# A change to a kernel

A Trainium2 kernel in raw Bass. Each change is traced through the code before it is run; then its result is given, and at the end why.

## The inputs

From the reference program:

~~~python
D_MODEL = 1024
BATCH = 1
SEQ = 2048
DEPTH = 1
CHUNK = 64
NORM_EPS = 1e-6
POOL_WIDTH = D_MODEL // 4
POOL_WINDOWS = (2, 4, 8, 16)
POOL_GROUPS = len(POOL_WINDOWS)
POOL_GROUP_DIM = POOL_WIDTH // POOL_GROUPS
ATTN_HEAD_DIM = 64
ATTN_HEADS = D_MODEL // 256
ATTN_V_DIM = 2 * ATTN_HEAD_DIM
ATTN_QK_WIDTH = ATTN_HEADS * 2 * ATTN_HEAD_DIM
ATTN_V_WIDTH = ATTN_HEADS * ATTN_V_DIM
ROPE_THETA = 10000.0
Q_BLOCK = 128
SSM_WIDTH = D_MODEL // 4
SSM_GROUP_DIM = 16
SSM_GROUPS = SSM_WIDTH // SSM_GROUP_DIM
SSM_STATE = 64
DT_MIN = 0.001
DT_MAX = 0.1
IN_WIDTH = POOL_WIDTH + 2 * ATTN_QK_WIDTH + ATTN_V_WIDTH + SSM_WIDTH
N_BRANCHES = 3
MOE_GROUPS = 4
EXPERTS_PER_GROUP = 8
N_EXPERTS = MOE_GROUPS * EXPERTS_PER_GROUP
TOP_K_EXPERT = 2
EXPERT_FF = 512
MOE_BLOCK = 128
kernel_name = "hybrid_chunk_causal_pool_diffattn_s5_hmoe"
~~~

The reference program's inputs, by name, type and shape:

~~~text
x: float32 [1, 2048, 1024]
c: float32 [1, 1024]
positions: int32 [1, 2048]
ada_w: float32 [1, 1024, 6144]
ada_b: float32 [1, 6144]
norm1_g: float32 [1, 1024]
w_in: float32 [1, 1024, 2048]
pool_w: float32 [1, 4, 64, 64]
pool_scale: float32 [1, 256]
q_norm_g: float32 [1, 64]
k_norm_g: float32 [1, 64]
lambda_q1: float32 [1, 64]
lambda_k1: float32 [1, 64]
lambda_q2: float32 [1, 64]
lambda_k2: float32 [1, 64]
subln_g: float32 [1, 128]
lam_re: float32 [1, 16, 64]
lam_im: float32 [1, 16, 64]
log_dt: float32 [1, 16]
b_re: float32 [1, 16, 64, 16]
b_im: float32 [1, 16, 64, 16]
c_re: float32 [1, 16, 16, 64]
c_im: float32 [1, 16, 16, 64]
d_skip: float32 [1, 256]
glu_w: float32 [1, 256, 256]
glu_b: float32 [1, 256]
proj_a: float32 [1, 256, 1024]
proj_b: float32 [1, 512, 1024]
proj_c: float32 [1, 256, 1024]
gate_w: float32 [1, 1024, 3072]
gate_b: float32 [1, 3072]
w_out: float32 [1, 1024, 1024]
norm2_g: float32 [1, 1024]
router_g_w: float32 [1, 1024, 4]
router_g_b: float32 [1, 4]
router_e_w: float32 [1, 1024, 32]
router_e_b: float32 [1, 32]
moe_w1: float32 [1, 32, 1024, 512]
moe_w3: float32 [1, 32, 1024, 512]
moe_w2: float32 [1, 32, 512, 1024]
~~~

## The kernel

This version passes the check below. Parts that the changes do not touch are left out, as marked.

~~~python
import math
from contextlib import ExitStack
import numpy as np
import concourse.bass as bass
from concourse import mybir
F32 = mybir.dt.float32
F32R = mybir.dt.float32r
I32 = mybir.dt.int32
U32 = mybir.dt.uint32
ALU = mybir.AluOpType
ACT = mybir.ActivationFunctionType
AX = mybir.AxisListType.X
P = 128
T = 2048
D = 1024
KD = D // P
# ... lines 17 to 72 left out
        self.eng, self.sem, self.n = eng, sem, 0
# ... lines 74 to 78 left out
class Stage:
    def __init__(self, nc, name):
        self.nc, self.name, self.ctx, self.sems = nc, name, ExitStack(), []
# ... lines 82 to 85 left out
    def sb(self, name, shape, dt=F32):
        return self.ctx.enter_context(self.nc.sbuf_tensor(f"{self.name}_{name}", shape, dt))
    def ps(self, name, shape):
        return self.ctx.enter_context(self.nc.psum_tensor(f"{self.name}_{name}", shape, F32))
    def sem(self, name):
        s = self.ctx.enter_context(self.nc.semaphore(f"{self.name}_{name}"))
        self.sems.append(s)
        return s
    def kept_sem(self, name):
        s = self.nc.semaphore(f"{self.name}_{name}")
        KEPT.append(s)
        return s.__enter__()
# ... lines 98 to 104 left out
def wrap_angle(nc, link, ang, tmp):
    parts, rest = [], 2 * math.pi
# ... lines 107 to 118 left out
def gate_plan():
    wanted = [7] * 4 + [5] * 4 + [3] * 8
    first, last = KD, 2 * KD
    slots, placed, owed = [], first, 0
    total = 12 * KD
    for i in range(NT):
        n = i // 4 + 2
        row = []
        for j in range(n):
            owed += wanted[i] / n
            room = KD - placed % KD
# ... lines 130 to 137 left out
def stage_attention(nc, g, h_hi, h_lo, late_hi, late_lo, wt):
    RING = 3
# ... lines 140 to 143 left out
    for row in slots:
# ... lines 145 to 153 left out
    with Stage(nc, "att") as s:
# ... lines 155 to 158 left out
        S = s.sb("S", [P, RING, 2, T])
# ... lines 160 to 163 left out
        raw, w_hi, w_lo = wt["raw"], wt["w_hi"], wt["w_lo"]
# ... lines 165 to 168 left out
        mx = s.sb("mx", [P, RING, 2, 4])
# ... lines 170 to 172 left out
        ss = s.sb("ss", [P, NT])
        bank = [s.ps(f"bank{i}", [P, 512]) for i in range(8)]
# ... lines 175 to 180 left out
        with nc.Block() as block:
            @block.sync
            def _(sp):
# ... lines 184 to 203 left out
                for h in range(HEADS):
                    for u in range(NU):
# ... lines 206 to 213 left out
                        if u == NU - 1:
                            y_hi, y_lo = S[:, (NT * h + NT - 1) % RING, 0, :], S[:, (NT * h + NT - 1) % RING, 1, :]
# ... lines 216 to 230 left out
            def _(pe):
# ... lines 232 to 265 left out
                def gate(gn):
# ... lines 267 to 290 left out
                for h in range(HEADS):
# ... lines 292 to 301 left out
                    for i in range(NT):
                        ahead = list(range(first_pair[i + 2], first_pair[i + 3])) if i + 2 < NT else []
# ... lines 304 to 425 left out
            def _(dve):
# ... lines 427 to 485 left out
                for h in range(HEADS):
                    for i in range(NT):
# ... lines 488 to 493 left out
                        ahead = list(range(first_pair[i + 2], first_pair[i + 3])) if i + 2 < NT else []
# ... lines 495 to 527 left out
    return {"raw": wt["raw"], "w_hi": wt["w_hi"] + [sb("gw_hi2", [P, KD, P], F32R, ctx)],
            "w_lo": wt["w_lo"] + [sb("gw_lo2", [P, KD, P], F32R, ctx)],
            "out": sb("gate_out", [P, 2, 512], ctx=ctx),
            "gb": gate_bias}
class GateFill:
    def __init__(self, nc, g, sems, tiles, h_hi, h_lo, c0, count, ring, last=False, crossed=False):
        self.nc, self.g, self.tiles, self.h_hi, self.h_lo = nc, g, tiles, h_hi, h_lo
        self.c0, self.count, self.ring, self.last = c0, count, ring, last
        self.bank = [sems.ps("gate_bank0", [P, 512]), sems.ps("gate_bank1", [P, 512])]
        self.raw_ready, self.w_high, self.w_split = sems.sem("raw_ready"), sems.sem("w_high"), sems.sem("w_split")
# ... lines 538 to 547 left out
        sp.dma_start(self.tiles["raw"][:], src[:, :, bass.ds((self.c0 + j) * P, P)]).then_inc(self.raw_ready, 16)
# ... lines 549 to 553 left out
    def store(self, sp, u, load=True):
# ... lines 555 to 559 left out
        sp.dma_start(self.g["gateT"][bass.ds(self.c0 + j, 1), :, at].rearrange("a p n -> p (a n)"),
                     self.tiles["out"][:, u % 2, :]).then_inc(self.stored[u % 2], 16)
    def wait_all(self, sp):
        sp.wait_ge(self.raw_ready, 16 * self.loads)
        for b in range(2):
            sp.wait_ge(self.stored[b], 16 * self.count)
    def higher(self, act, j):
        if self.last and j + 1 >= self.count:
            return
        if j >= 1:
            act.wait_ge(self.raw_ready, 16 * j)
# ... lines 571 to 573 left out
        self.nc.scalar.copy(self.tiles["w_hi"][b][:].rearrange("p k n -> p (k n)"),
                            self.tiles["raw"][:].rearrange("p k n -> p (k n)")).then_inc(self.w_high, 1)
    def lower(self, pool, j):
        pool.wait_ge(self.w_high, j + 1)
        b = (self.ring + j + 1) % 3
        self.nc.gpsimd.tensor_tensor(self.tiles["w_lo"][b][:].rearrange("p k n -> p (k n)"), self.tiles["raw"][:].rearrange("p k n -> p (k n)"),
                                     self.tiles["w_hi"][b][:].rearrange("p k n -> p (k n)").bitcast(F32), ALU.subtract).then_inc(self.w_split, 1)
    def out(self, act, u):
# ... lines 582 to 584 left out
        self.nc.scalar.activation(self.tiles["out"][:, u % 2, :], self.bank[u % 2][:], ACT.Identity,
                                  bias=self.tiles["gb"][:, self.c0 + self.unit(u)[0]:self.c0 + self.unit(u)[0] + 1]).then_inc(self.placed, 1)
        if u % 2 == 1 and u // 2 + 1 < self.count:
            self.higher(act, u // 2 + 1)
    def group(self, pe, n):
# ... lines 590 to 593 left out
        if k == 0 and j >= 1:
            pe.wait_ge(self.w_split, j)
# ... lines 596 to 602 left out
def stage_pool(nc, g, uc, tiles, h_hi, h_lo):
    with Stage(nc, "pooling") as s:
# ... lines 605 to 610 left out
        first = s.sb("first", [P, 2, 16])
        bank = [s.ps(f"bank{i}", [P, 512]) for i in range(6)]
# ... lines 613 to 615 left out
        y_high, y_split, y_stored = s.sem("y_high"), s.sem("y_split"), s.sem("y_stored")
        h_ready = s.sem("h_ready")
        fill = GateFill(nc, g, s, tiles, h_hi, h_lo, 0, 3, 0, crossed=True)
        with nc.Block() as block:
            @block.sync
            def _(sp):
                sp.dma_start(ua[:, 0, :], g["zT"][0]).then_inc(u_ready[0], 16)
                sp.dma_start(h_hi[1][:].bitcast(F32), g["late_hi"][:, :, 512:1024]).then_inc(h_ready, 16)
                sp.dma_start(h_lo[1][:].bitcast(F32), g["late_lo"][:, :, 512:1024]).then_inc(h_ready, 16)
# ... lines 625 to 631 left out
                for c in range(2):
                    sp.dma_start(uc[:, c, :], g["zT"][C0 // P + c]).then_inc(c_ready, 16)
# ... lines 634 to 636 left out
                for n in range(8):
# ... lines 638 to 642 left out
                    sp.dma_start(g["y_hi"][:, c, at], ya_hi[:, c, at].bitcast(F32)).then_inc(y_stored, 16)
                    sp.dma_start(g["y_lo"][:, c, at], ya_lo[:, c, at].bitcast(F32)).then_inc(y_stored, 16)
# ... lines 645 to 647 left out
                sp.wait_ge(y_stored, 256)
# ... lines 649 to 688 left out
            def _(dve):
# ... lines 690 to 711 left out
                for n in range(8):
                    c, tb = n // TB, n % TB
                    at = slice(tb * 512, (tb + 1) * 512)
# ... lines 715 to 721 stand in the diff
        UY = s.sb("UY", [P, 2, GROUPS, SL * 16])
        B1, B2 = s.sb("B1", [P, GROUPS, 16]), s.sb("B2", [P, GROUPS, 16])
# ... lines 724 to 730 left out
        pw = s.sb("pw", [P, 2, SL + 1, GROUPS])
        prev = s.sb("prev", [P, 2, GROUPS, SL])
# ... lines 733 to 740 stand in the diff
        c1 = s.sb("c1", [P, GU, 16])
        M1 = s.sb("M1", [P, GU, P])
        TT = s.sb("TT", [P, GU, P])
        X = s.sb("X", [P, GU, SC + 1])
        RJ, R, ucp, U = (ycT[:].rearrange("p a n -> p (a n)")[:, i * 1024:(i + 1) * 1024] for i in range(4))
# ... lines 746 to 751 left out
        bank = [s.ps(f"bank{i}", [P, 512]) for i in range(6)]
        names = ("small dve_done act_done exped exped2 wrapped sined turned placed c_turned ready "
                 "e_ready u_copied u_turned u_placed m_turned m_placed k_summed k_placed v_summed v_placed "
# ... lines 755 to 766 stand in the diff
                for j, n in enumerate(("lam_re", "lam_im")):
                    for r in range(2):
                        sp.dma_start(lam[:, j, r * 64:(r + 1) * 64], g[n][0]).then_inc(q["small"], 16)
                sp.dma_start(dt[:], g["log_dt"].broadcast_to([P, GROUPS])).then_inc(q["small"], 16)
# ... lines 771 to 777 left out
                cols(nc, sp, dcol[:, 0, :], g["d_skip"], 2, q["small"])
                cols(nc, sp, dcol[:, 1, :], g["glu_b"], 2, q["small"])
                sp.dma_start(glu[:], g["glu_w"][0].rearrange("(k p) n -> p k n", p=P)).then_inc(q["small"], 16)
                for u in range(8):
                    fill.store(sp, u)
# ... lines 783 to 790 stand in the diff
                    sp.wait_ge(q["y_split"], n + 1)
                    sp.dma_start(g["y_hi"][:, 6 + c, at], yc_hi[:, n % 2, :].bitcast(F32)).then_inc(y_stored[n % 2], 16)
# ... lines 793 to 798 stand in the diff
                for b in range(2):
                    sp.wait_ge(y_stored[b], 128)
# ... lines 801 to 805 left out
            def _(pe):
# ... lines 807 to 885 left out
                for n, (hc, f, i0) in enumerate(units):
                    if n >= 4:
                        pe.wait_ge(q["skipped"], n - 3)
# ... lines 889 to 897 left out
                for n in range(8):
# ... lines 899 to 905 left out
                    mm.then_inc(q["opened"], 1)
# ... lines 907 to 1147 left out
    return {"raw": sb("w_raw", [P, KD, P]),
            "w_hi": [sb(f"w_hi{b}", [P, KD, P], F32R) for b in range(2)],
            "w_lo": [sb(f"w_lo{b}", [P, KD, P], F32R) for b in range(2)]}
def stage_project(nc, g, rooms, h_hi, h_lo, wt):
# ... lines 1152 to 1163 left out
    raw, w_hi, w_lo = wt["raw"], wt["w_hi"], wt["w_lo"]
# ... lines 1165 to 1174 left out
    with Stage(nc, "project") as s:
# ... lines 1176 to 1188 left out
        sq = s.sb("sq", [P, D])
        brow = sq[0:1, :]
        cexp, bcol, n1 = s.sb("cexp", [P, KD]), s.sb("bcol", [P, 2 * KD]), s.sb("n1", [P, KD])
        col, ss = s.sb("col", [P, 2 * KD]), s.sb("ss", [P, NT])
        bank = [s.ps(f"bank{i}", [P, 512]) for i in range(8)]
# ... lines 1194 to 1203 left out
        def at512(tb):
            return slice(tb % 2 * 512, tb % 2 * 512 + 512)
        with nc.Block() as block:
# ... lines 1207 to 1326 left out
            def _(pe):
# ... lines 1328 to 1330 left out
                def row(r):
# ... lines 1332 to 1390 left out
            def _(act):
# ... lines 1392 to 1460 left out
                for j, name in enumerate(("lambda_q1", "lambda_k1", "lambda_q2", "lambda_k2")):
                    act.dma_start(g["att_lq"][:, j], g[name].broadcast_to([P, DH])).then_inc(q["later"], 16)
# ... lines 1463 to 1485 left out
            def _(dve):
                link = Chain(dve, q["dve_done"])
                ccol = g["ccol"]
                def split(c):
                    dve.wait_ge(q["w_high"], c + 1)
                    nc.vector.tensor_tensor(w_lo[c % 2][:].rearrange("p k n -> p (k n)"), raw[:].rearrange("p k n -> p (k n)"),
                                            w_hi[c % 2][:].rearrange("p k n -> p (k n)").bitcast(F32), ALU.subtract).then_inc(q["w_split"], 1)
                def add(k):
                    dve.wait_ge(early_ready[k % AR], 16 * (k // AR + 1))
                    if k == 0:
                        nc.vector.tensor_scalar(sums, early[0], ccol[:, 0:1], None, ALU.mult).then_inc(f["added"], 1)
                    else:
                        dve.wait_ge(f["added"], k)
                        nc.vector.scalar_tensor_tensor(sums, early[k % AR], ccol[:, k:k + 1], sums, ALU.mult, ALU.add).then_inc(f["added"], 1)
                def scale(i):
                    dve.wait_ge(f["rooted"], i + 1)
                    nc.vector.reciprocal(ss[:, i:i + 1], ss[:, i:i + 1]).then_inc(f["reduced"], 1)
                    if on_dve(i):
                        dve.wait_ge(f["reduced"], i + 1)
                        nc.vector.tensor_scalar(x[:, i % XR, :], x[:, i % XR, :], ss[:, i:i + 1], None, ALU.mult).then_inc(f["scaled_dve"], 1)
# ... lines 1506 to 1582 left out
                for n in range(2 * TB - 2, NU + 2):
# ... lines 1584 to 1600 left out
                    if 1 <= n <= NU and not is_z[n - 1]:
                        norm(n - 1)
# ... lines 1603 to 1609 stand in the diff
    ks = [(0, 2), (2, 4), (6, 2)]
    projs = [(g[n][0], k0) for n, (k0, kn) in zip(("proj_a", "proj_b", "proj_c"), ks) for _ in range(kn)]
    gateT = g["gateT"].rearrange("(b k) p n -> p k b n", b=3)
    x_t = g["x"][0].rearrange("(t p) n -> p t n", p=P)
# ... lines 1614 to 1627 stand in the diff
        mix_stored = [s.sem("mix_stored0"), s.sem("mix_stored1")]
        def at512(n):
            return slice(n * 512, (n + 1) * 512)
        def load_piece(sp, n):
            nh, k = (n % PIECES) // KD, n % KD
            if n < PIECES:
                w, k0 = projs[k]
                src = w[(k - k0) * P:(k - k0 + 1) * P, at512(nh)]
            else:
                src = g["w_out"][0][k * P:(k + 1) * P, at512(nh)]
            sp.dma_start(raw[:, n % RAW, :], src).then_inc(raw_ready[n % RAW], 16)
        def load_group(sp, b, hi, lo, tb):
            sp.dma_start(y_hi[b][:].bitcast(F32), hi[:, :, at512(tb)]).then_inc(y_ready[b], 16)
            sp.dma_start(y_lo[b][:].bitcast(F32), lo[:, :, at512(tb)]).then_inc(y_ready[b], 16)
        def load_slice(sp, b, hi, lo, tb, k, sem):
            sp.dma_start(y_hi[b][:, k, :].bitcast(F32), hi[:, k, at512(tb)]).then_inc(sem, 16)
            sp.dma_start(y_lo[b][:, k, :].bitcast(F32), lo[:, k, at512(tb)]).then_inc(sem, 16)
        def slices(m):
            j = m % KD - (1 if m < KD else 0)
            return range(8 * j // 6, 8 * (j + 1) // 6) if 0 <= j < 6 else range(0)
        def later(m):
# ... lines 1649 to 1655 stand in the diff
            dve.wait_ge(q["w_high"], n + 1)
# ... lines 1657 to 1663 stand in the diff
        names = ("small zeroed readied dve_done summed added squared rooted scaled shifted turned placed routed moved returned logged x1_made rows_ready shifted_logits diffed exped")
        q.update({n: s.sem(n) for n in names.split()})
        x_ready = [s.sem(f"x_ready{i}") for i in range(RX)]
# ... lines 1667 to 1682 stand in the diff
                eng.wait_ge(mix_stored[b], 32 * (NU // 2))
        with nc.Block() as block:
            @block.sync
# ... lines 1686 to 1692 stand in the diff
                    sp.dma_start(g["mix_hi"][:, j, at512(tb)], mx_hi[:, m % 2, :].bitcast(F32)).then_inc(mix_stored[m % 2], 16)
# ... lines 1694 to 1706 stand in the diff
                for m in range(NU):
                    tb = m // KD
# ... lines 1709 to 1713 left out
                    for k in slices(m):
                        if tb + 1 < TB:
                            load_slice(sp, (tb + 1) % 2, g["y_hi"], g["y_lo"], tb + 1, k, y_ready[(tb + 1) % 2])
                        else:
                            load_slice(sp, 0, g["mix_hi"], g["mix_lo"], 0, k, y_ready[0])
                    if tb == 1:
                        n = PIECES + m % KD
                        sp.wait_ge(q["w_split"], n - RAW + 1)
                        load_piece(sp, n)
                    if m >= NU - 3:
                        i = m - NU + 3
                        if i < 2:
                            load_x(i)
                        sp.dma_start(rows[:, i, :], g["rows"][i:i + 1, :].broadcast_to([P, D])).then_inc(q["rows_ready"], 16)
                    if m >= 1:
                        store_mix(m - 1)
                    if m + 3 < NU:
                        sp.wait_ge(q["mixed"], m + 1)
                        load_gates(m + 3)
                store_mix(NU - 1)
                for n in range(PIECES + RAW, 2 * PIECES):
                    sp.wait_ge(q["w_split"], n - RAW + 1)
                    load_piece(sp, n)
# ... lines 1737 to 1740 left out
                sp.dma_start(wr[:, :, 0:4], g["router_g_w"][0].rearrange("(k p) n -> p k n", p=P)).then_inc(q["small"], 16)
                sp.dma_start(r["rb"][:, 0:4], g["router_g_b"].broadcast_to([P, 4])).then_inc(q["small"], 16)
                sp.dma_start(r["rb"][:, 4:36], g["router_e_b"].broadcast_to([P, 32])).then_inc(q["small"], 16)
                sp.dma_start(wr[:, :, 4:36], g["router_e_w"][0].rearrange("(k p) n -> p k n", p=P)).then_inc(q["small"], 16)
                load_x(2)
                for i in range(NT):
                    sp.wait_ge(q["x1_made"], i + 1)
                    sp.dma_start(x1_t[:, i, :], x[:, i % RX, :]).then_inc(x1_stored[i % RX], 16)
                    sp.wait_ge(q["shifted"], i + 1)
                    sp.dma_start(h2_t[:, i, :], h2[:, i % 2, :]).then_inc(h2_stored[i % 2], 16)
                    if 1 <= i < NT - 2:
                        sp.wait_ge(x1_stored[(i - 1) % RX], 16 * ((i - 1) // RX + 1))
# ... lines 1753 to 1756 left out
                for i in range(RX):
                    sp.wait_ge(x1_stored[i], 16 * len(range(i, NT, RX)))
# ... lines 1759 to 1761 left out
            def _(pe):
                for m in range(NU):
# ... lines 1764 to 1767 left out
                    if m >= 2:
                        pe.wait_ge(q["multiplied"], 3 * (m - 1))
# ... lines 1770 to 1777 stand in the diff
                            pe.matmul(to[:], w_hi[:, k, at], y_hi[b][:, k, :], start=k == k0, stop=False)
                            pe.matmul(to[:], w_hi[:, k, at], y_lo[b][:, k, :], start=False, stop=False)
                            mm = pe.matmul(to[:], w_lo[:, k, at], y_hi[b][:, k, :], start=False, stop=k == k0 + kn - 1)
                        mm.then_inc(q["merged"], 1)
                def product(i, nh):
                    b = (i // 4) % 2
                    if i % 4 == 0 and nh == 0:
                        pe.wait_ge(y_ready[b], 512 + 32 * (i // 8 + b))
                    if i >= 2:
                        pe.wait_ge(q["added"], 2 * (i - 2) + nh + 1)
                    own = slice((i % 4) * P, (i % 4 + 1) * P)
                    to = bank[(i % 2) * 2 + nh]
                    if i < 2:
                        pe.wait_ge(q["multiplied"], 3 * NU - 5 + 2 * i + nh)
                    for k in range(KD):
                        if i == 0:
                            pe.wait_ge(q["w_split"], PIECES + nh * KD + k + 1)
# ... lines 1795 to 1798 left out
                def turn(i):
                    pe.wait_ge(q["shifted"], i + 1)
# ... lines 1801 to 1807 left out
                def route(i):
# ... lines 1809 to 1815 left out
                    mm.then_inc(q["routed"], 1)
                def back(i):
# ... lines 1818 to 1820 left out
                    pe.transpose(bank[7][:, 0:36], lt[:, i % 2, :], const(g, "ident")[0:36, 0:36]).then_inc(q["returned"], 1)
                for i in range(2):
                    for nh in range(2):
                        product(i, nh)
# ... lines 1825 to 1834 left out
                    if 1 <= i <= NT:
                        back(i - 1)
# ... lines 1837 to 1844 stand in the diff
                open_gates(1)
                for m in range(NU):
# ... lines 1847 to 1849 left out
                    nc.scalar.copy(mx_hi[:, m % 2, :], mx[:, m % 2, :]).then_inc(q["mix_high"], 1)
# ... lines 1851 to 1865 left out
                for i in range(NT + 2):
                    if i < NT:
# ... lines 1868 to 1870 left out
                        nc.scalar.activation(sq[:], x[:, i % RX, :], ACT.Square, accum_out=ss[:, i:i + 1]).then_inc(q["squared"], 1)
                        act.wait_ge(q["squared"], i + 1)
                        nc.scalar.activation(ss[:, i:i + 1], ss[:, i:i + 1], ACT.Sqrt, scale=1.0 / D, bias=eps[:]).then_inc(q["rooted"], 1)
                    if 1 <= i <= NT:
                        j = i - 1
                        for half in range(2):
                            act.wait_ge(q["turned"], 2 * j + half + 1)
                            if j >= 2:
                                act.wait_ge(q["routed"], j - 1)
                            nc.scalar.copy(h2T[:, j % 2, half * 4:half * 4 + 4, :], bank[4 + half][:].rearrange("p (a n) -> p a n", n=P)).then_inc(q["placed"], 1)
                        act.wait_ge(q["routed"], j + 1)
                        if j >= 2:
                            act.wait_ge(q["returned"], j - 1)
                        nc.scalar.copy(lt[:, j % 2, :], bank[6][0:36, (j % 2) * P:(j % 2 + 1) * P]).then_inc(q["moved"], 1)
                    if i >= 2:
                        j = i - 2
                        act.wait_ge(q["returned"], j + 1)
                        nc.scalar.copy(lg[:, j, :], bank[7][:, 0:36]).then_inc(q["logged"], 1)
# ... lines 1889 to 1893 left out
            def _(dve):
                def low(m):
                    dve.wait_ge(q["mix_high"], m + 1)
                    nc.vector.tensor_tensor(mx_lo[:, m % 2, :], mx[:, m % 2, :], mx_hi[:, m % 2, :].bitcast(F32),
                                            ALU.subtract).then_inc(q["mix_split"], 1)
# ... lines 1899 to 1905 stand in the diff
                        dve.wait_ge(q["mix_split"], m - 1)
                    dve.wait_ge(q["merged"], 3 * m + 1)
                    nc.vector.tensor_tensor(to, gate[0], ps[0], ALU.mult).then_inc(q["multiplied"], 1)
                    dve.wait_ge(q["merged"], 3 * m + 2)
                    nc.vector.tensor_tensor(gate[1], gate[1], ps[1], ALU.mult).then_inc(q["multiplied"], 1)
# ... lines 1911 to 1913 left out
                    nc.vector.tensor_tensor(gate[1], to, gate[1], ALU.add)
                    dve.wait_ge(q["merged"], 3 * m + 3)
                    nc.vector.tensor_tensor(gate[2], gate[2], ps[2], ALU.mult).then_inc(q["multiplied"], 1)
                    dve.wait_ge(q["multiplied"], 3 * m + 3)
                    nc.vector.tensor_tensor(to, gate[1], gate[2], ALU.add).then_inc(q["mixed"], 1)
                    for n in later(m):
                        piece_low(dve, n)
                    if m > NU - 4:
                        for n in range(2):
                            piece_low(dve, PIECES + 2 * (m - 1 - NU + 4) + n)
                low(NU - 1)
                for n in range(2):
                    piece_low(dve, PIECES + 6 + n)
                link = Chain(dve, q["dve_done"])
                nc.vector.memset(eps[:], EPS).then_inc(q["readied"], 1)
                for n in range(PIECES + KD, 2 * PIECES):
                    piece_low(dve, n)
                def add(i):
                    dve.wait_ge(x_ready[i % RX], 16 * (i // RX + 1))
                    for nh in range(2):
                        dve.wait_ge(q["summed"], 2 * i + nh + 1)
                        if i >= 1:
                            dve.wait_ge(q["x1_made"], i)
                        nc.vector.tensor_tensor(t[:, at512(nh)], bank[(i % 2) * 2 + nh][:], rows[:, 0, at512(nh)], ALU.mult).then_inc(q["added"], 1)
                    dve.wait_ge(q["added"], 2 * i + 2)
                    nc.vector.tensor_tensor(x[:, i % RX, :], x[:, i % RX, :], t[:], ALU.add).then_inc(q["x1_made"], 1)
                def scale(i):
                    dve.wait_ge(q["rooted"], i + 1)
                    link(nc.vector.reciprocal(ss[:, i:i + 1], ss[:, i:i + 1]))
                    if i >= 2:
                        dve.wait_ge(q["turned"], 2 * (i - 1))
                        dve.wait_ge(h2_stored[i % 2], 16 * (i // 2))
                    nc.vector.scalar_tensor_tensor(h2[:, i % 2, :], x[:, i % RX, :], ss[:, i:i + 1], rows[:, 2, :], ALU.mult, ALU.mult).then_inc(q["scaled"], 1)
                tt, ts = nc.vector.tensor_tensor, nc.vector.tensor_scalar
                part = lambda at, n, last: r["routes"][:, at:at + n].rearrange("p (t e) -> p t e", e=last)
                all_cand, all_em, all_top = part(2080, 16, 4), part(2112, 128, NE), part(2240, 32, 8)
                all_at, ef, all_best = part(2272, 32, 8).bitcast(U32), part(2304, 8, 4), r["routes"][:, 2312:2316]
                groups = [(0, 4), (4, 8), (8, 12), (12, 14), (14, 16)]
                def over(a, n):
                    return a.unsqueeze(2).broadcast_to([P, a.shape[1], n])
                def route_group(c):
# ... lines 1955 to 1960 left out
                    link(tt(lg[:, own], lg[:, own], r["rb"][:].unsqueeze(1).broadcast_to([P, n, 36]), ALU.add))
                    gl, el = lg[:, own, 0:4], lg[:, own, 4:36]
# ... lines 1963 to 1971 left out
                    link(tt(em.rearrange("p t (a b) -> p t a b", b=8), el.rearrange("p t (a b) -> p t a b", b=8),
                            cand.unsqueeze(3).broadcast_to([P, n, 4, 8]), ALU.add))
                def route_choice(c):
# ... lines 1975 to 1980 left out
                    for a in range(2):
                        link(nc.vector.tensor_copy(ef[:, a, :n], top_at[:, :, a]))
                        link(tt(r["hot"][a][:, own], const(g, "iota").unsqueeze(1).broadcast_to([P, n, NE]), over(ef[:, a, :n], NE), ALU.is_equal))
                    link(tt(r["picked"][:, own], r["hot"][0][:, own], r["hot"][1][:, own], ALU.add))
                    for i in range(*groups[c]):
                        link(tt(r["before"][:, i + 1, :], r["before"][:, i, :], r["picked"][:, i, :], ALU.add))
                    dve.wait_ge(q["diffed"], c + 1)
                first_done(dve)
                dve.wait_ge(q["rows_ready"], 48)
                for i in range(NT):
                    add(i)
                    scale(i)
                    if i in (6, 10, 14):
# ... lines 1994 to 2000 left out
            def _(pool):
                first_done(pool)
                nc.gpsimd.memset(wr[:], 0.0).then_inc(q["zeroed"], 1)
                pool.wait_ge(q["rows_ready"], 48)
                for i in range(NT):
                    pool.wait_ge(q["scaled"], i + 1)
                    nc.gpsimd.tensor_tensor(h2[:, i % 2, :], h2[:, i % 2, :], rows[:, 1, :], ALU.add).then_inc(q["shifted"], 1)
        s.end()
def stage_moe(nc, g, r, lg):
    w1, w3 = (g[n][0].rearrange("e (k p) n -> e p k n", p=P) for n in ("moe_w1", "moe_w3"))
    w2 = g["moe_w2"][0].rearrange("e (k p) n -> e p k n", p=P)
# ... lines 2012 to 2014 left out
    NBK, LAST = NB_OUT, 4
    R, PW, P13, P2, KS = 5, 1024, 8, 2, 2
    PP = P13 + P2
    h2 = g["h2"]
    with Stage(nc, "moe") as s:
        y = s.sb("y", [P, D])
        hm = s.sb("hm", [P, FF])
        x = s.sb("x", [P, D])
# ... lines 2023 to 2028 left out
        row = s.sb("row", [P, D])
# ... lines 2030 to 2035 left out
        rest, tokens_f = s.sb("rest", [P, NBK]), s.sb("tokens_f", [P, NBK])
        next_tok, spare_row = s.sb("next_tok", [P, NT]), s.sb("spare_row", [P, 1])
        room = [SLOT]
# ... lines 2039 to 2046 left out
        O, M, before = r["hot"], r["picked"], r["before"]
# ... lines 2048 to 2062 left out
        x_ready = s.kept_sem("x_ready")
        acc_added = s.kept_sem("acc_added")
        rows_in, rows_out = s.kept_sem("rows_in"), s.kept_sem("rows_out")
# ... lines 2066 to 2073 left out
        def raw(at, p):
            return W[:, bass.ds(at + p * PW, PW)]
        def raw_2(at, k, first=0, n=PW):
            return W[:, bass.ds(at + (W2_AT + k * PW + first), n)]
        def slot(p, first=False):
            return p % R if first else (p + P13) % R
        with nc.Block() as block:
            @block.sync
            def _(sp):
# ... lines 2083 to 2107 left out
                sp.dma_start(row[:], g["rows"][3:4, :].broadcast_to([P, D])).then_inc(q["row_ready"], 16)
# ... lines 2109 to 2216 left out
            def _(act):
# ... lines 2218 to 2235 left out
                def gate(b, first=False):
# ... lines 2237 to 2257 left out
                def turn(b, last=False, final=False):
# ... lines 2259 to 2262 left out
                    if last:
                        act.wait_ge(q["acc_done"], 1)
                        for n in range(4):
                            rows = slice(n * (T // 4), (n + 1) * (T // 4))
# ... lines 2267 to 2285 left out
            def _(dve):
# ... lines 2287 to 2391 left out
                tt(slot_row[:], rest[:], tokens_f[:], ALU.add).then_inc(q["slots_made"], 1)
# ... lines 2393 to 2509 left out
def program(nc, g):
    g["rows"] = nc.dram_tensor("rows", (4, D), F32, kind="Internal").ap()
# ... lines 2512 to 2518 left out
    g["gateT"] = nc.dram_tensor("gateT", (3 * KD, P, T), F32, kind="Internal").ap()
    g["h2"] = nc.dram_tensor("h2", (T, D), F32, kind="Internal").ap()
    g["acc"] = nc.dram_tensor("acc", (T + P, D), F32, kind="Internal").ap()
    with ExitStack() as keep:
        def sb(name, shape, dt=F32, ctx=keep):
            return ctx.enter_context(nc.sbuf_tensor(name, shape, dt))
# ... lines 2525 to 2529 left out
        with nc.sbuf_tensor("early0", [P, KD * D], F32) as early0:
# ... lines 2531 to 2533 left out
        with ExitStack() as halves:
            h_hi = [sb("h_hi0", [P, KD, T // 2], F32R, halves),
                    shared[:].rearrange("p a k n -> p (a k n)").rearrange("p (k n) -> p k n", k=KD)]
            h_lo = sb("h_lo0", [P, KD, T // 2], F32R, halves)
            with nc.sbuf_tensor("early1", [P, KD * D], F32) as early1:
                pass
            with nc.sbuf_tensor("h_lo1", [P, KD, T // 2], F32R) as h_lo1:
                weight_room.enter_context(nc.sbuf_tensor("right_line", [P, 88], F32, side="right"))
                g["att_lq"] = weight_room.enter_context(nc.sbuf_tensor("att_lq", [P, 4, DH], F32, side="right"))
                wt = weight_tiles(lambda name, shape, dt=F32: weight_room.enter_context(nc.sbuf_tensor(name, shape, dt, side="right")))
                stage_project(nc, g, [early0, early1], h_hi, [h_lo, h_lo1], wt)
            stage_attention(nc, g, h_hi[0], h_lo, late_hi, late_lo, wt)
        with ExitStack() as mixers:
            h_hi = [late_hi, sb("late1_hi", [P, KD, 512], F32R, mixers)]
            h_lo = [late_lo, sb("late1_lo", [P, KD, 512], F32R, mixers)]
            uc = sb("uc", [P, 2, T], ctx=mixers)
# ... lines 2550 to 2561 stand in the diff
        r["routes"] = routes
    part = lambda at, n, last: r["routes"][:, at:at + n].rearrange("p (t e) -> p t e", e=last)
# ... lines 2564 to 2570 stand in the diff
    import concourse.bacc as _bacc
    from concourse.bass_utils import run_bass_kernel_spmd as _run
# ... lines 2573 to 2581 left out
    g["out"] = nc.dram_tensor("out", (1, T, D), F32, kind="ExternalOutput").ap()
# ... lines 2583 to 2585 left out
~~~

## The check

Each version is built for the chip and then run in the instruction-level simulator with its race detector on. The run must end, and the outputs must be finite and agree with the reference within bounds. A version can fail by a data race, a semaphore race, a deadlock, NaN or inf, wrong values, a read of memory that it has not written, or a refusal by the build. The simulator fills memory that was never written with NaN and refuses most reads of bytes that still belong to an earlier tile. The race detector takes semaphore waits and drains, with what follows from them, as order. Queue order serves between TensorE's matmuls and transposes, except in the row-tile case below; on another engine it does not order a compute instruction's write after an earlier compute instruction's read, whatever the distance. It also counts as data races, when nothing orders them, two engines on one PSUM bank and 32-partition quadrant, reads included; two matmuls from different row tiles of one tiling mode into one bank and quadrant; and two Pool instructions in which different Q7 cores both read or both write the same 16 partitions, the cores being counted from each operand's start partition. A wait on an engine's compute instruction covers its earlier compute instructions. Most reads of SBUF or PSUM bytes last written under another tensor's name are refused, padding included.

## Change 1, to the kernel above

~~~diff
--- before.py
+++ after.py
@@ -715,7 +715,7 @@
                     dve.wait_ge(y_high, n + 1)
                     nc.vector.tensor_tensor(ya_lo[:, c, at], ya[:, c, at], ya_hi[:, c, at].bitcast(F32), ALU.subtract).then_inc(y_split, 1)
         s.end()
-def stage_ssm(nc, g, uc, ycT, tiles, h_hi, h_lo):
+def stage_ssm(nc, g, uc, ycT, last, ahead, tiles, h_hi, h_lo):
     GU = 4
     LEVELS = (SC - 1).bit_length()
     with Stage(nc, "ssm") as s:
@@ -733,8 +733,7 @@
         pfwd = s.sb("pfwd", [P, 2, GROUPS, SL])
         ap = s.sb("ap", [P, 2, LEVELS, GROUPS])
         t = [s.sb(f"t{i}", [P, GROUPS]) for i in range(6)]
-        dcol = s.sb("dcol", [P, 2, 2])
-        glu = s.sb("glu", [P, 2, 256])
+        dcol, glu, yc_hi, yc_lo = last["dcol"], last["glu"], last["yc_hi"], last["yc_lo"]
         E = s.sb("E", [P, GU, 2 * SL, 16])
         Et = s.sb("Et", [P, GU, SL, 16])
         M2 = s.sb("M2", [P, GU, SL, 16])
@@ -755,12 +754,13 @@
                  "rj_ready r_ready stepped scanned y_summed y_placed m2_ready y_turned skipped squared "
                  "gated gelued glued opened y_high y_split set_up").split()
         q = {n: s.sem(n) for n in names}
-        yc_hi, yc_lo = s.sb("yc_hi", [P, 2, 512], F32R), s.sb("yc_lo", [P, 2, 512], F32R)
         y_stored = [s.sem("y_stored0"), s.sem("y_stored1")]
         TURNS = GROUPS // GU
         G2 = 2 * math.sqrt(2 / math.pi)
         units = [(hc, f, i0) for hc in range(2) for f in range(2) for i0 in (0, 4)]
         fill = GateFill(nc, g, s, tiles, h_hi, h_lo, 3, 21, 0, last=True)
+        ahead.update({n: s.kept_sem(n) for n in ("raw_landed", "y_landed", "sg0_landed", "sg1_landed")})
+        gateT = g["gateT"].rearrange("(b k) p n -> p k b n", b=3)
         with nc.Block() as block:
             @block.sync
             def _(sp):
@@ -783,8 +783,23 @@
                 for tn in range(TURNS):
                     for u in range(8 + 6 * tn, 14 + 6 * tn):
                         fill.store(sp, u)
+                def load_weights():
+                    for n, k0, kn in (("proj_a", 0, 2), ("proj_b", 2, 4), ("proj_c", 6, 2)):
+                        sp.dma_start(ahead["raw"][:, k0:k0 + kn, :],
+                                     g[n][0][:, 0:512].rearrange("(k p) n -> p k n", p=P)).then_inc(ahead["raw_landed"], 16)
+                def load_y(n, k0, k1):
+                    sp.dma_start(ahead[n][:, k0:k1, :].bitcast(F32), g[n][:, k0:k1, 0:512]).then_inc(ahead["y_landed"], 16)
+                def load_gates(m):
+                    sp.dma_start(ahead[f"sg{m}"][:], gateT[:, m, :, 0:512]).then_inc(ahead[f"sg{m}_landed"], 16)
                 for u in range(32, 38):
                     fill.store(sp, u)
+                    if u == 32:
+                        sp.wait_ge(q["skipped"], 8)
+                        load_weights()
+                    if u in (33, 34):
+                        load_y(("y_hi", "y_lo")[u - 33], 0, 6)
+                    if u in (35, 36):
+                        load_gates(u - 35)
                 for n in range(8):
                     c, tb = n % 2, n // 2
                     at = slice(tb * 512, (tb + 1) * 512)
@@ -793,6 +808,11 @@
                     sp.dma_start(g["y_lo"][:, 6 + c, at], yc_lo[:, n % 2, :].bitcast(F32)).then_inc(y_stored[n % 2], 16)
                     if n in (4, 6):
                         fill.store(sp, 36 + n // 2)
+                    if n == 4:
+                        sp.wait_ge(y_stored[0], 32)
+                        sp.wait_ge(y_stored[1], 32)
+                        load_y("y_hi", 6, 8)
+                        load_y("y_lo", 6, 8)
                 fill.store(sp, 40)
                 fill.store(sp, 41)
                 fill.wait_all(sp)
@@ -1603,7 +1623,7 @@
                     if n < NU and not is_z[n]:
                         rope(n)
         s.end()
-def stage_merge_out(nc, g, lg, r):
+def stage_merge_out(nc, g, ahead, lg, r):
     NU = KD * TB
     PIECES = 2 * KD
     RAW = 8
@@ -1614,14 +1634,27 @@
     x1_t = g["acc"][0:T, :].rearrange("(t p) n -> p t n", p=P)
     h2_t = g["h2"].rearrange("(t p) n -> p t n", p=P)
     with Stage(nc, "out") as s:
-        raw = s.sb("raw", [P, RAW, 512])
+        s.sb("line", [P, 40])
+        raw = ahead["raw"]
         w_hi, w_lo = s.sb("w_hi", [P, KD, D], F32R), s.sb("w_lo", [P, KD, D], F32R)
-        y_hi = [s.sb(f"y_hi{b}", [P, KD, 512], F32R) for b in range(2)]
-        y_lo = [s.sb(f"y_lo{b}", [P, KD, 512], F32R) for b in range(2)]
+        y_hi = [ahead["y_hi"], s.sb("y_hi1", [P, KD, 512], F32R)]
+        y_lo = [ahead["y_lo"], s.sb("y_lo1", [P, KD, 512], F32R)]
+        rows = s.sb("rows", [P, 3, D])
+        with ExitStack() as first:
+            mx_lo = first.enter_context(nc.sbuf_tensor("out_mx_lo", [P, 2, 512], F32R))
+            mx = first.enter_context(nc.sbuf_tensor("out_mx", [P, 2, 512], F32))
+        h2T = s.sb("h2T", [P, 2, KD, P])
+        s.sb("landed", [P, 3, KD, 512])
+        wr = s.sb("wr", [P, KD, P])
+        h2 = s.sb("h2", [P, 2, D])
+        with ExitStack() as first:
+            sg = [ahead["sg0"], ahead["sg1"], first.enter_context(nc.sbuf_tensor("out_sg2", [P, 3, 512], F32))]
+        t = s.sb("t", [P, D])
+        lt = s.sb("lt", [36, 2, P])
+        s.sb("rest", [P, 256])
         bank = [s.ps(f"bank{i}", [P, 512]) for i in range(8)]
         raw_ready = [s.sem(f"raw_ready{i}") for i in range(RAW)]
         y_ready = [s.sem("y_ready0"), s.sem("y_ready1")]
-        y_first = [s.sem(f"y_first{k}") for k in range(KD)]
         g_ready = [s.sem(f"g_ready{i}") for i in range(3)]
         names = "w_high w_split merged multiplied mixed mix_high mix_split opened"
         q = {n: s.sem(n) for n in names.split()}
@@ -1649,7 +1682,10 @@
             return range(KD + 3 * m, min(KD + 3 * m + 3, PIECES)) if m < 3 else range(0)
         def piece_high(act, n):
             nh, k = (n % PIECES) // KD, n % KD
-            act.wait_ge(raw_ready[n % RAW], 16 * (n // RAW + 1))
+            if n < RAW:
+                act.wait_ge(ahead["raw_landed"], 48)
+            else:
+                act.wait_ge(raw_ready[n % RAW], 16 * (n // RAW))
             nc.scalar.copy(w_hi[:, k, at512(nh)], raw[:, n % RAW, :]).then_inc(q["w_high"], 1)
         def piece_low(dve, n):
             nh, k = (n % PIECES) // KD, n % KD
@@ -1657,7 +1693,6 @@
             nc.vector.tensor_tensor(w_lo[:, k, at512(nh)], raw[:, n % RAW, :], w_hi[:, k, at512(nh)].bitcast(F32),
                                     ALU.subtract).then_inc(q["w_split"], 1)
         RX = 3
-        rows = s.sb("rows", [P, 3, D])
         x = s.sb("x", [P, RX, D])
         ss = s.sb("ss", [P, NT])
         eps = s.sb("eps", [P, 1])
@@ -1667,16 +1702,8 @@
         x1_stored = [s.sem(f"x1_stored{i}") for i in range(RX)]
         h2_stored = [s.sem("h2_stored0"), s.sem("h2_stored1")]
         with ExitStack() as first:
-            sg = first.enter_context(nc.sbuf_tensor("out_sg", [P, 3, 3, 512], F32))
-            mx = first.enter_context(nc.sbuf_tensor("out_mx", [P, 2, 512], F32))
             mx_hi = first.enter_context(nc.sbuf_tensor("out_mx_hi", [P, 2, 512], F32R))
-            mx_lo = first.enter_context(nc.sbuf_tensor("out_mx_lo", [P, 2, 512], F32R))
-        wr = s.sb("wr", [P, KD, P])
-        h2 = s.sb("h2", [P, 2, D])
-        t = s.sb("t", [P, D])
-        h2T = s.sb("h2T", [P, 2, KD, P])
         sq = s.sb("sq", [P, D])
-        lt = s.sb("lt", [36, 2, P])
         def first_done(eng):
             eng.wait_ge(q["mix_split"], NU)
             for b in range(2):
@@ -1686,7 +1713,7 @@
             def _(sp):
                 def load_gates(m):
                     j, tb = m % KD, m // KD
-                    sp.dma_start(sg[:, m % 3], gateT[:, j, :, at512(tb)]).then_inc(g_ready[m % 3], 16)
+                    sp.dma_start(sg[m % 3][:], gateT[:, j, :, at512(tb)]).then_inc(g_ready[m % 3], 16)
                 def store_mix(m):
                     j, tb = m % KD, m // KD
                     sp.wait_ge(q["mix_split"], m + 1)
@@ -1694,13 +1721,7 @@
                     sp.dma_start(g["mix_lo"][:, j, at512(tb)], mx_lo[:, m % 2, :].bitcast(F32)).then_inc(mix_stored[m % 2], 16)
                 def load_x(i):
                     sp.dma_start(x[:, i % RX, :], x_t[:, i, :]).then_inc(x_ready[i % RX], 16)
-                for n in range(RAW):
-                    load_piece(sp, n)
-                    load_slice(sp, 0, g["y_hi"], g["y_lo"], 0, n, y_first[n])
-                    if n == 5:
-                        load_gates(0)
-                for m in range(1, 3):
-                    load_gates(m)
+                load_gates(2)
                 for n in range(RAW, PIECES):
                     sp.wait_ge(q["w_split"], n - RAW + 1)
                     load_piece(sp, n)
@@ -1770,8 +1791,8 @@
                     for br, (k0, kn) in enumerate(ks):
                         to = bank[(m % 2) * 3 + br]
                         for k in range(k0, k0 + kn):
-                            if m == 0:
-                                pe.wait_ge(y_first[k], 32)
+                            if m == 0 and k == 0:
+                                pe.wait_ge(ahead["y_landed"], 64)
                             if tb == 0:
                                 pe.wait_ge(q["w_split"], (j // 4) * KD + k + 1)
                             at = slice(j * P, (j + 1) * P)
@@ -1837,8 +1858,11 @@
             @block.scalar
             def _(act):
                 def open_gates(m):
-                    act.wait_ge(g_ready[m % 3], 16 * (m // 3 + 1))
-                    nc.scalar.activation(sg[:, m % 3], sg[:, m % 3], ACT.Sigmoid).then_inc(q["opened"], 1)
+                    if m < 2:
+                        act.wait_ge(ahead[f"sg{m}_landed"], 16)
+                    else:
+                        act.wait_ge(g_ready[m % 3], 16 * (m // 3 + (1 if m % 3 == 2 else 0)))
+                    nc.scalar.activation(sg[m % 3][:], sg[m % 3][:], ACT.Sigmoid).then_inc(q["opened"], 1)
                 for n in range(KD):
                     piece_high(act, n)
                 open_gates(0)
@@ -1899,7 +1923,7 @@
                 for n in range(KD):
                     piece_low(dve, n)
                 for m in range(NU):
-                    gate = [sg[:, m % 3, br, :] for br in range(3)]
+                    gate = [sg[m % 3][:, br, :] for br in range(3)]
                     to, ps = mx[:, m % 2, :], [bank[(m % 2) * 3 + br][:] for br in range(3)]
                     dve.wait_ge(q["opened"], m + 1)
                     if m >= 2:
@@ -2550,12 +2574,18 @@
             tiles = gate_tiles(sb, mixers, wt, g["gate_bias"])
             stage_pool(nc, g, uc, tiles, h_hi, h_lo)
             ycT = sb("ycT", [P, 2, T], ctx=mixers)
-            stage_ssm(nc, g, uc, ycT, tiles, h_hi, h_lo)
+            last = {"yc_hi": sb("yc_hi", [P, 2, 512], F32R, mixers), "yc_lo": sb("yc_lo", [P, 2, 512], F32R, mixers),
+                    "dcol": sb("dcol", [P, 2, 2], ctx=mixers), "glu": sb("glu", [P, 2, 256], ctx=mixers)}
+            with ExitStack() as room:
+                ahead = {"raw": sb("out_raw", [P, 8, 512], F32, room), "y_hi": sb("out_y_hi0", [P, KD, 512], F32R, room),
+                         "y_lo": sb("out_y_lo0", [P, KD, 512], F32R, room),
+                         "sg0": sb("out_sg0", [P, 3, 512], F32, room), "sg1": sb("out_sg1", [P, 3, 512], F32, room)}
+            stage_ssm(nc, g, uc, ycT, last, ahead, tiles, h_hi, h_lo)
         weight_room.close()
         shared_room.close()
-        moe_part(nc, g, sb)
+        moe_part(nc, g, ahead, sb)
         consts_room.close()
-def moe_part(nc, g, sb):
+def moe_part(nc, g, ahead, sb):
     r = {"wt": sb("wt", [P, 2, NT]), "dest": sb("dest", [P, 2, NT], U32), "blk": sb("blk", [1, 289], I32), "rb": sb("rb", [P, 36]),
          "eg": sb("eg", [P, NT, 4]), "sm": sb("sm", [P, NT])}
     with nc.sbuf_tensor("routes", [P, 4096], F32) as routes:
@@ -2564,7 +2594,7 @@
     r["hot"], r["picked"], r["before"] = [part(a * 512, 512, NE) for a in range(2)], part(1024, 512, NE), part(1536, 544, NE)
     spent = CONSTS["half"][0]
     lg = g["consts"][:, spent:spent + NT * 36].rearrange("p (t e) -> p t e", e=36)
-    stage_merge_out(nc, g, lg, r)
+    stage_merge_out(nc, g, ahead, lg, r)
     stage_moe(nc, g, r, lg)
 def kernel(**inputs):
     import numpy as _np
~~~

### Trace

1. Hunks in order.
- `stage_ssm` gains `last` and `ahead`. `dcol`, `glu`, `yc_hi`, `yc_lo` move to the caller.
- Four kept semaphores appear: `raw_landed`, `y_landed`, `sg0_landed`, `sg1_landed`.
- The sync queue of `stage_ssm` gets `load_weights`, `load_y`, `load_gates` among the stores u=32..36, and a second `load_y` pair after n==4.
- `stage_merge_out` takes `raw`, `y_hi[0]`, `y_lo[0]`, `sg0`, `sg1` from `ahead`, drops `y_first`, and lays its SBUF out afresh with fillers `line`, `landed`, `rest`.
- `piece_high`, `open_gates`, the first PE wait and the gate indexing follow the new counts.
- `program` allocates `last`, then opens and closes `room` for `ahead`; `moe_part` passes `ahead` on.

2. Semaphore counts.
- `raw_landed`: three DMAs of 16 give 48, and `act.wait_ge(ahead["raw_landed"], 48)` asks for all of it.
- `y_landed`: two early and two late loads give 64, matching the PE wait of 64.
- Each gate semaphore gets 16 and is waited for at 16.
- `raw_ready[b]`: the first load is now piece n=8, and `16 * (n // RAW)` gives 16 for n=8..15, 32 for 16..23, 48 for 24..31. These agree.
- `g_ready[0]`: m=3 is its first load; 16*(3//3+0)=16. `g_ready[2]`: m=2 gives 16*(0+1)=16, m=5 gives 32. These agree.
- `y_ready[0]`: the first y group never incremented it, before or after, so 512 in `product` is unaffected.

3. Do the late y loads read stored data? For tb=0 the stores are n=0 and n=1, c=0 and 1, one per `y_stored[b]`, two DMAs each, 32. The waits of 32 come at n==4, when later DMAs have also incremented the same semaphores (n=2 and n=4 on `y_stored[0]`). The Trainium skill's DMA page warns that a shared semaphore can be filled by a later DMA's partial increments. Whether n=2 is held behind n=0's full count depends on `yc_hi[:, n % 2]` reuse: the writer must wait for `y_stored` before overwriting. That wait stands in left-out lines, and `y_split` n+1 follows it. A plausible closure, but not a printed one.

4. Overlay in `stage_ssm`. `room` closes before the stage opens, so the 60 KiB of `ahead` lies under the stage's first tiles. `sp.wait_ge(q["skipped"], 8)` covers the eight units. Whether the gelu scratch or any later tile falls within those 60 KiB is in left-out lines; nothing printed settles it.

5. Do the `ahead` addresses match the fillers in `stage_merge_out`? Measured from where `shared` starts, with 32-byte rounding: shared 32 KiB, late1 pair 32, `uc` 16, gate tiles 4+4+4=12, `ycT` 16, `yc_hi`/`yc_lo` 8, `dcol` 16 bytes rounded to 32, `glu` 2 KiB. That is 118 KiB + 32 B.
In `moe_part`: wt 128, dest 128, blk 1156 rounded to 1184, rb 144 rounded to 160, eg 256, sm 64, in all 1920 B. Then `line` 160, `w_hi`+`w_lo` 64 KiB, y pair 32, `rows` 12, `h2T` 8: 116 KiB + 2080 B = 118 KiB + 32 B. So `landed` (48 KiB) lies on raw, y_hi, y_lo; `wr`+`h2` (12 KiB) on sg0, sg1; `t`+`lt`+`rest` (6 KiB) on sg2. The address match holds.

6. Reuse of these overlays. `h2T` lies on `mx_lo` and `mx`; `wr`, `h2`, `t` lie on gates. The Pool memset of `wr` and the DVE path wait in `first_done` for `mix_split` NU and the mix stores. `h2T` is written by ACT after `turned`, which follows `shifted`, behind `first_done`. Closed by these waits.

7. What else lies at the base of the stage? `with nc.sbuf_tensor("routes", [P, 4096], F32) as routes:` contains only `r["routes"] = routes`; `part = ...` is already dedented. So `routes` (16 KiB) is released before `stage_merge_out`, yet used through `r`. It spans 1920 to 18304 B from the base. Formerly the first tile there was `raw`, [P, 8, 512] = 16 KiB, exactly those bytes, and `raw` is dead once the last pieces are split. Now the first tiles are `line` (1920..2080) and `w_hi` (2080..34848). Therefore `routes` lies over `line` and almost four of the eight k rows of `w_hi`.

8. Is `w_hi` still live when `routes` is written? The second half of the stage puts `w_out` into `w_hi` through `piece_high`, and `product(i, nh)` multiplies with it for all i=0..15. The DVE loop has `if i in (6, 10, 14):`, whose body is left out, but the routing functions write `all_em = part(2112, 128, NE)`, `all_cand` and `r["hot"]`, `r["picked"]`, `r["before"]`, all inside `routes`. Element 2112 is byte 8448, at 10368 from the base, or 8288 within `w_hi`: row k=2, columns from 24. `r["hot"][0]` starts at `routes` byte 0 and, past the first 160 bytes, lies on k=0.

9. Is any order present between these writes and the PE reads? `product(7)` waits for `added` 2*5+nh+1, that is, add(5). `product(8)` waits for add(6). The DVE at i=6 waits for `summed` of product 6 in `add(6)` and for `rooted`; routing group (0, 4) can depend on logits of tiles 0..3. No printed DVE wait covers products 7 and 8, which run beside the routing, and products 9..15 remain in any case. The DVE write into `w_hi` bytes and the PE read of `w_hi` are therefore unordered. Products after add(7) would read bytes last written under the name `routes`, a refusal of its own.

10. Could routing be deferred past all products? Groups 0 to 2 correspond to i in 6, 10, 14, and tile 15's product follows add(13), so even the third trip stands beside a live `w_hi`. The overlap is not rescued.

11. Weighing. Counts and the address match hold; the clash of `routes` with `w_hi` is on every schedule. It is first met as an unordered DVE write against PE reads at about i=6, a data race; the name refusal at a following product is the close second, and wrong values would come after. The forecast is a data race.

Verdict before the run: it fails with a data race (chance of passing: 5 in 100).

### Result

The version failed with a data race.

~~~text
RaceCondition: Single-core race (core 0)
WRITE(routes) without proper synchronization with prior op READ(out_w_hi) which is PE instruction #7880, but this WRITE is only synchronized with PE instructions through #7866.
Prior Instruction I-17263 :  PE Matmult out=[dt.float32@out_bank2_set:[[512, 128], [1, 512]]] in=[dt.float32r@out_w_hi_set+1024:[[8192, 128], [1, 512]], dt.float32r@out_y_lo1_set+896:[[4096, 128], [1, 128]]] start_tensor_calc=False stop_tensor_calc=False tile_size=(128, 128) tile_position=(0, 0) 
Current Instruction I-19066 : DVE Memset wait:S[out_small]>=64 out=[dt.float32@routes_set+1536:[[4096, 128], [1, 32]]] mode=Const constant=0  update:S[out_dve_done]++1
~~~

## Trying a fix

Steps 7 to 9 found this fault. DVE's Memset at `routes` element 1536 covers base bytes 8064 to 8192, elements 1496 to 1528 of `w_hi`; PE instruction #7880, within `product(7, 0)`, reads elements 1024 to 1536 there, while DVE is synchronized only through #7866.

~~~diff
--- before.py
+++ after.py
@@ -1636,16 +1636,17 @@
     with Stage(nc, "out") as s:
         s.sb("line", [P, 40])
+        with ExitStack() as first:
+            mx_lo = first.enter_context(nc.sbuf_tensor("out_mx_lo", [P, 2, 512], F32R))
+            mx = first.enter_context(nc.sbuf_tensor("out_mx", [P, 2, 512], F32))
+        s.sb("under_routes", [P, 4096])
         raw = ahead["raw"]
         w_hi, w_lo = s.sb("w_hi", [P, KD, D], F32R), s.sb("w_lo", [P, KD, D], F32R)
         y_hi = [ahead["y_hi"], s.sb("y_hi1", [P, KD, 512], F32R)]
         y_lo = [ahead["y_lo"], s.sb("y_lo1", [P, KD, 512], F32R)]
+        wr = s.sb("wr", [P, KD, P])
+        h2T = s.sb("h2T", [P, 2, KD, P])
+        h2 = s.sb("h2", [P, 2, D])
+        s.sb("landed", [P, 2, KD, 512])
         rows = s.sb("rows", [P, 3, D])
-        with ExitStack() as first:
-            mx_lo = first.enter_context(nc.sbuf_tensor("out_mx_lo", [P, 2, 512], F32R))
-            mx = first.enter_context(nc.sbuf_tensor("out_mx", [P, 2, 512], F32))
-        h2T = s.sb("h2T", [P, 2, KD, P])
-        s.sb("landed", [P, 3, KD, 512])
-        wr = s.sb("wr", [P, KD, P])
-        h2 = s.sb("h2", [P, 2, D])
         with ExitStack() as first:
             sg = [ahead["sg0"], ahead["sg1"], first.enter_context(nc.sbuf_tensor("out_sg2", [P, 3, 512], F32))]
@@ -1746,5 +1747,4 @@
                         if i < 2:
                             load_x(i)
-                        sp.dma_start(rows[:, i, :], g["rows"][i:i + 1, :].broadcast_to([P, D])).then_inc(q["rows_ready"], 16)
                     if m >= 1:
                         store_mix(m - 1)
@@ -1753,4 +1753,6 @@
                         load_gates(m + 3)
                 store_mix(NU - 1)
+                for i in range(3):
+                    sp.dma_start(rows[:, i, :], g["rows"][i:i + 1, :].broadcast_to([P, D])).then_inc(q["rows_ready"], 16)
                 for n in range(PIECES + RAW, 2 * PIECES):
                     sp.wait_ge(q["w_split"], n - RAW + 1)
~~~

`routes` now meets only `line`, the reserve and the spent `mx` pair. The space total is unchanged: `wr` completes 116 KiB plus 160 bytes before `raw`. `h2T` and `h2` reuse `raw` after its splits; `rows` reuses `sg0` and `sg1`, and its loads follow the `mix_split` wait of `store_mix(NU - 1)`. The count of 48 stays. Main risk: the early loads in `stage_ssm`, which rest on left-out lines. Chance of passing: 77 in 100.

The patched version passed the check.

The run bears out the patch as a whole: it cures the clash, but no hunk was run alone, and it was not run on a chip. It gives up the `rows` loads beside the last three merge steps; those loads now follow `store_mix(NU - 1)`. The early loads stay. The cause's "within `product(7, 0)`" is too firm: the offset and bank also fit `product(15, 0)`; 7 is likely.

## Why change 1 failed

The rule comes from the check: a write and another engine's read of the same bytes need an order from waits or drains. Releasing a tensor frees its bytes to later tiles, although a kept handle still writes them. Only the position of a spent tile protected them before.

A chip would be harmed (not run): product 9 waits for `added` from add(7), which the DVE issues after that memset if the trip is i=6, so it multiplies by overwritten weights.

The trace in hindsight. The forecast was right. Steps 7 to 9 decided it and hold: the released `routes`, its span over `w_hi`, and the missing wait between the later products and routing. The message's offsets agree with the 160-byte shift.

Steps 3 and 4 rested on left-out lines. The patched version leaves the `y_stored` waits and the overlay in `stage_ssm` as they were, so the check accepts them; the chip is not settled. Step 8's routing at i=6 was inferred from names, and step 10's match of groups to trips is a guess. Step 9's refusal by name was not reached in the first run and does not appear in the patched version.

To carry over. When a stage's allocations are reordered, check every tensor released earlier but still used through a kept handle: lay its bytes over the new tiles and ask which are still live.
